# A change to a kernel

A Trainium2 kernel in raw Bass. Each change is traced through the code before it is run; then its result is given, and at the end why.

## The inputs

From the reference program:

~~~python
D_MODEL = 2048
BATCH = 1
SEQ = 256
DEPTH = 1
CHUNK = 64
Q_BLOCK = 128
EPS = 1e-6
SB_HEADS = 8
SB_HEAD_DIM = 128
SB_WIDTH = SB_HEADS * SB_HEAD_DIM
MLA_HEADS = 8
MLA_NOPE_DIM = 128
MLA_ROPE_DIM = 64
MLA_QK_DIM = MLA_NOPE_DIM + MLA_ROPE_DIM
MLA_V_DIM = 128
MLA_WIDTH = MLA_HEADS * MLA_V_DIM
Q_LORA_RANK = 512
KV_LORA_RANK = 256
ROPE_THETA = 10000.0
D_MIX = SB_WIDTH + MLA_WIDTH
IN_SPLITS = (SB_WIDTH, SB_WIDTH, SB_WIDTH, SB_WIDTH,
             Q_LORA_RANK, KV_LORA_RANK, MLA_ROPE_DIM, MLA_WIDTH)
D_IN = sum(IN_SPLITS)
N_META = 16
HEAD_DIM = 128
D_ATTN = D_MODEL // 2
ATTN_HEADS = D_ATTN // HEAD_DIM
POOL_WINDOWS = (2, 4, 8, 16)
N_POOL_GROUPS = len(POOL_WINDOWS)
D_POOL = D_MODEL // 2
POOL_GROUP_DIM = D_POOL // N_POOL_GROUPS
D_FF = 11 * D_MODEL // 4
CONV_WIDTH = 3
SPLIT_SIZES = (D_ATTN, D_ATTN, D_ATTN, ATTN_HEADS, D_POOL, D_MODEL, D_MODEL)
SPLIT_IDX = tuple(int(i) for i in np.cumsum(SPLIT_SIZES)[:-1])
D_IN_2 = sum(SPLIT_SIZES)
def setup_inputs(seed=0):
    out = dict(first_inputs(seed))
    for name, value in second_inputs(seed + 1).items():
        if name != "x":
            out[name + "_2"] = value
    return out
def setup_inputs(seed=0):
    import zlib
    import numpy as np
    out = dict(_drawn_inputs(seed))
    spreads = {}
    factors = {'q_norm_w': 6.258,
     'kv_norm_w': 3.954,
     'mix_pre_g_2': 3.861,
     'mix_post_g_2': 4.403,
     'ffn_pre_g_2': 3.787,
     'ffn_conv_b_2': 4.082,
     'ffn_post_g_2': 5.618}
    for name, (base, spread) in spreads.items():
        noise = np.random.default_rng([zlib.crc32(name.encode()), seed]).standard_normal(out[name].shape)
        drawn = base * np.exp(spread * noise) if base else spread * noise
        out[name] = __import__('jax').numpy.asarray(drawn.astype(out[name].dtype))
    for name, factor in factors.items():
        out[name] = (out[name] * factor).astype(out[name].dtype)
    return out
~~~

## The kernel

This version passes the check below. Parts that the changes do not touch are left out, as marked.

~~~python
from contextlib import ExitStack
import numpy as np
import concourse.bass as bass
from concourse import mybir
F32 = mybir.dt.float32
F32R = mybir.dt.float32r
I32 = mybir.dt.int32
ALU = mybir.AluOpType
ACT = mybir.ActivationFunctionType
AX = mybir.AxisListType
P = 128
D = 2048
SEQ = 256
META = 16
L2 = SEQ + META
HALO = 2
T0 = META - HALO
NQ = L2 - T0
KD = D // P
EPS = 1e-6
HEADS = 8
# ... lines 22 to 27 left out
QB = NQ // 3
KL = [T0 + QB * (i + 1) for i in range(3)]
POOL_W = (2, 4, 8, 16)
# ... lines 31 to 34 left out
C_ID, C_ONE, C_NTRI, C_NONE, C_ROT = 0, 128, 256, 384, 512
C_CAUSAL = 640
C_FREQ = C_CAUSAL + QB
C_EYE8 = C_FREQ + 1
C_ROWSEL = C_EYE8 + 8
C_COLMASK = C_ROWSEL + 128
# ... lines 41 to 43 left out
V_BQKV, V_BU, V_BGA, V_BGP = 94, 118, 126, 142
# ... lines 45 to 77 left out
PHASES = [
# ... lines 79 to 90 left out
    Phase("G", 3, [(1024, 1)] * 24),
    Phase("H", 4, [(1024, 1)] * 8),
    Phase("I0", 2, [(1024, 2)] * 8),
# ... lines 94 to 99 stand in the diff
        ph.first = first
        assert ph.iters == 1 or ph.n % RAW == 0
        per, ph.full = [0] * RAW, []
# ... lines 103 to 111 left out
class Steps:
    def __init__(self, eng, sem):
        self.eng, self.sem, self.base, self.n, self.it, self.stride = eng, sem, 0, 0, None, 0
    def mark(self, ins):
        self.n += 1
        ins.then_inc(self.sem, 1)
    def sync(self):
        if self.it is None:
            if self.base + self.n > 0:
                self.eng.wait_ge(self.sem, self.base + self.n)
        else:
            self.eng.wait_ge(self.sem, self.it * self.stride + (self.base + self.n))
    def loop(self, it, stride):
        self.base, self.n, self.it, self.stride = self.base + self.n, 0, it, stride
    def done(self, iters):
        assert self.n == self.stride, f"stride is {self.n}, not {self.stride}"
        self.base, self.n, self.it = self.base + iters * self.stride, 0, None
def build(nc, a, out):
    ph = plan()
    off = [(nc.sbuf_base + 63) // 64 * 64]
    end = nc.sbuf_usable_end
    def region(nbytes):
        o = off[0]
        off[0] += (nbytes + 31) // 32 * 32
        assert off[0] <= end, (off[0], end)
        return o
    def at(o, name, shape, dt=F32):
        return nc.alloc_sbuf_tensor_at(name, shape, dt, offset=o)
# ... lines 140 to 146 stand in the diff
    Y_REG = region(KD * L2 * 4)
    yT = at(Y_REG, "yT", [P, KD, L2])
    MB = KD * NQ * 4
    M_REG = region(2 * MB)
# ... lines 151 to 162 left out
    rstd = at(region(L2 * 4), "rstd", [P, L2])
    root = at(region(L2 * 4), "root", [P, L2])
    stat = at(region(24 * 4), "stat", [P, 24])
    nmx, den, rden = stat[:, 0:4], stat[:, 4:8], stat[:, 8:12]
    b_f = at(region(32), "b_f", [8, 1])
    bqs = at(region(32), "bqs", [P, HEADS])
    x_in = at(M_REG, "x_in", [P, 2, D])
    meta_in = at(M_REG + 2 * D * 4, "meta_in", [META, D])
# ... lines 171 to 176 stand in the diff
    gpost = at(H_REG, "gpost", [P, D])
    o_tok = at(H_REG + D * 4, "o_tok", [P, 2, D])
    def area(o, limit, *parts):
        r, o0 = [], o
        for name, shape, dt in parts:
            r.append(at(o, name, shape, dt))
            o += (int(np.prod(shape[1:])) * 4 + 31) // 32 * 32
        assert o - o0 <= limit, (parts[0][0], o - o0, limit)
        return r
# ... lines 186 to 200 left out
    uT, augR, augL, fz, fq, fk, fv, ones8, tf = area(
        M_REG, 2 * MB, ("uT", [P, HEADS, 16 + L2], F32), ("augR", [40, HEADS, L2], F32), ("augL", [40, NQ], F32),
        ("fz", [8, 3, L2], F32), ("fq", [P, NQ], F32), ("fk", [P, L2], F32), ("fv", [P, L2], F32),
        ("ones8", [40, L2], F32), ("tf", [P, 4, L2], F32))
    d_hi, d_lo = area(M_REG + HEADS * (16 + L2) * 4, 8704 + 1056 + 3264 + 1056 + 3 * 1088,
# ... lines 206 to 211 stand in the diff
    pt = nc.alloc_psum_tensor("pt", [P, 8, 512], F32)
    ident, ones = cst[:, C_ID:C_ID + P], cst[:, C_ONE:C_ONE + P]
    ntri, nones, rot = cst[:, C_NTRI:C_NTRI + P], cst[:, C_NONE:C_NONE + P], cst[:, C_ROT:C_ROT + P]
    L1T, QT, KT2 = slice(META, L2), slice(T0, L2), slice(0, L2)
    def number(p, it, j):
        return p.first + it * p.n + j
    with ExitStack() as ctx:
        def sem(name):
            return ctx.enter_context(nc.semaphore(name))
        def sems(prefix, names):
            return [sem(prefix + n) for n in names.split()]
        raw_in = [sem(f"raw_in{i}") for i in range(RAW)]
        hi_done, lo_done, used = sems("w_", "hi_done lo_done used")
        act_st, dve_st, pool_st = sems("steps_", "act dve pool")
# ... lines 226 to 232 stand in the diff
            "sb_", "ev eg rec sg z ln sp spm ex e w vt pv mo mh")
        mix_rdy = sem("mix_rdy")
        C_ev, C_eg, C_rec, C_sg, C_rot, C_t1, C_rope, C_s, C_vt, C_mx, C_p, C_pn, C_pt, C_pe, C_pv, C_mo, C_mh = sems(
            "mla_", "ev eg rec sg rot t1 rope s vt mx p pn pt pe pv mo mh")
        y_ev, y_acc, y_cp, y_t = sems("y_", "ev acc cp t")
# ... lines 238 to 247 stand in the diff
            w_in1 = a["w_in"][0].rearrange("(k p) n -> p k n", p=P)
            w_in2 = a["w_in_2"][0].rearrange("(k p) n -> p k n", p=P)
            w_up = a["w_ffn_up_2"][0].rearrange("(k p) (f n) -> p k f n", p=P, f=2)
            def load(p, it, j, *pieces):
                g = number(p, it, j)
                if p.first + j >= RAW:
                    sp.wait_ge(lo_done, g - RAW + 1)
                    sp.sem_inc(sp_turn, 1)
                s = (p.first + j) % RAW
                assert len(pieces) == p.sizes[j][1]
                for dst, src in pieces:
                    sp.dma_start(dst(raw[:, s, :]), src).then_inc(raw_in[s], 16)
# ... lines 260 to 313 left out
            ups(ph["Gb"], 0, 0, 0)
# ... lines 315 to 319 left out
                    ups(ph["G"], b, 12 * e + 8, b * 2 + (2 + e))
# ... lines 321 to 327 left out
            with sp.Fori(0, 2) as it:
                ffn_up(ph["I0"], it, 0, it)
            with sp.Fori(0, 10) as b:
# ... lines 331 to 349 stand in the diff
            def ma(out_, l, r, start, stop=False):
                return nc.tensor.matmul(out_, l, r, start=start, stop=stop, skip_group_check=True)
            tr = nc.tensor.transpose
            def group(p, it, j, k0, nk, tiles, acts, k_all, bank_free=None):
                pe.wait_ge(lo_done, number(p, it, j) + 1)
                s = (p.first + j) % SPL
                width = p.sizes[j][0] // nk
                def products(kk, tile):
                    dst, cols, tok, opens = tile
# ... lines 359 to 363 left out
                if bank_free:
                    for n, tile in enumerate(tiles):
                        bank_free(n)
                        for kk in range(nk):
                            last = products(kk, tile)
                else:
                    for kk in range(nk):
                        for tile in tiles:
                            last = products(kk, tile)
# ... lines 373 to 390 stand in the diff
            tr(pt[:, 6, 0:NV1], vrow[0:NV1, 0, :], cst[0:NV1, C_ID:C_ID + NV1])
            tr(pt[:, 6, NV1:NV], vrow[0:NV2, 1, :], cst[0:NV2, C_ID:C_ID + NV2])
            for i in range(4):
                last = tr(pt[:, 7, 88 * i:88 * i + 88], vrow[0:88, 2 + i, :], cst[0:88, C_ID:C_ID + 88])
            last.then_inc(vec_t, 1)
            pe.wait_ge(x_land, 16)
            for b in range(8):
# ... lines 398 to 401 left out
                for i in range(4):
                    k, t = 2 * b + i // 2, i % 2
                    last = tr(pt[:, b % 6, i * P:i * P + P], x_in[:, t, k * P:k * P + P], ident)
# ... lines 405 to 492 left out
            def mla_values(c):
                pe.wait_ge(C_pe, c + 1)
                pe.wait_ge(C_vt, c + 1)
                for x in range(2):
                    ma(pt[:, 6, 256 * x:256 * x + 256], cvt[:, 2 * x, :], cpt[:, x, 0:256], x == 0)
                    last = ma(pt[:, 6, 256 * x + 128:256 * x + 256], cvt[:, 2 * x + 1, :], cpt[:, x, 256:384], False, True)
                last.then_inc(C_pv, 1)
# ... lines 500 to 552 left out
            def y_square_sum(norm, tok):
                w = tok.stop - tok.start
                pe.wait_ge(y_ev, 4 * norm)
                pe.wait_ge(y_acc, 2 * norm)
                for i in range(4):
                    ma(pt[:, 0, 0:w], ones, yacc[:, i, 0:w], i == 0)
                for i in range(4):
                    last = ma(pt[:, 0, 0:w], ones, ysq[:, i, 0:w], False, i == 3)
                last.then_inc(sq_sum, 1)
            mla_values(2)
            mla_rope(3)
            pe.wait_ge(C_ev, 20)
# ... lines 565 to 578 stand in the diff
                    pe.wait_ge(y_ev, c - 1)
                for j in range(8):
                    out_chunk(ph["D"], c, j, full)
# ... lines 582 to 585 left out
            def fg_scores(h):
                pe.wait_ge(F_b, h * 4 + 4)
# ... lines 588 to 590 left out
                for i, (b, o0) in enumerate(((4, 0), (4, KL[0]), (5, 0))):
                    s_ = pt[0:QB, b, o0:o0 + KL[i]]
# ... lines 593 to 595 left out
                    last = ma(s_[:, KL[i] - QB:KL[i]], cst[0:QB, C_ID:C_ID + QB], cst[0:QB, C_CAUSAL:C_CAUSAL + QB],
# ... lines 597 to 645 left out
            for g in range(4):
                if g == 1:
                    pe.wait_ge(F_ar, HEADS)
                if g >= 2:
                    pe.wait_ge(p_r, g - 1)
                pe.wait_ge(p_d, g + 1)
# ... lines 652 to 659 stand in the diff
                    if j % 4 == 0:
                        pe.wait_ge(g_ev, c * 2 - 1 + j // 4)
# ... lines 662 to 681 left out
                    out_chunk(ph["H"], c, j, MT)
            y_square_sum(2, MT)
# ... lines 684 to 701 stand in the diff
                for e in range(2):
# ... lines 703 to 716 stand in the diff
                            ma(bank, a_hi[:, kk, ts], w_hi[:, s, cs], opens and kk == 0)
# ... lines 718 to 728 stand in the diff
            st = Steps(act, act_st)
            def hi(p, it, j):
                base, s, step = p.full[j]
                g = number(p, it, j)
                act.wait_ge(raw_in[s], base if p.iters == 1 else it * step + base)
                if p.first + j >= SPL:
                    act.wait_ge(used, g - SPL + 1)
                n = p.sizes[j][0]
                A(w_hi[:, (p.first + j) % SPL, 0:n], raw[:, s, 0:n], ACT.Copy).then_inc(hi_done, 1)
            def small(dst, src):
                act.dma_start(dst, src).then_inc(small_in, 16)
# ... lines 740 to 762 left out
            def ramp(p, norm, tok, g, split):
                for j in range(8):
                    if j >= split:
                        hi(p, 0, j)
                    prep(norm, 2 * j, tok, g)
                    prep(norm, 2 * j + 1, tok, g)
            def sqrt_mean(dst, src, n):
                return A(dst, src, ACT.Sqrt, scale=1.0 / n, bias=EPS_AP)
# ... lines 771 to 875 left out
            def y_chunk(p, norm, c, tok):
                w = tok.stop - tok.start
                b = 4 * (c % 2)
                act.wait_ge(used, number(p, c, 7) + 1)
                if c >= 2:
                    act.wait_ge(y_acc, 2 * (norm - 1) + c - 1)
# ... lines 882 to 886 left out
            for j in range(8):
                hi(ph["D"], 0, j)
# ... lines 889 to 895 stand in the diff
                    mla_mix(3)
# ... lines 897 to 904 left out
            act.wait_ge(sq_sum, 2)
            sqrt_mean(root[:, L1T], pt[:, 0, 0:SEQ], D).then_inc(root_s, 1)
# ... lines 907 to 960 left out
            def sigmoid(c, which):
                act.wait_ge(g_ev, c * 2 + (which + 1))
                for n in range(2):
                    i = A((gsa, gsp)[which][:, n, :], (gta, gtp)[which][:, n, :], ACT.Sigmoid,
                          bias=vec[:, bass.ds(c * 2 + ((V_BGA, V_BGP)[which] + n), 1)])
                i.then_inc(g_sg, 1)
            def mixed(c):
                act.wait_ge(g_m, c + 1)
                A(mix_hi[:, bass.ds(c * 2, 2), :], gta[:], ACT.Copy).then_inc(g_mh, 1)
# ... lines 970 to 976 stand in the diff
                if j >= 5:
# ... lines 978 to 984 left out
            for g in range(4):
                act.wait_ge(used, number(ph["K"], 0, g) + 1)
                for n in range(2):
# ... lines 988 to 995 stand in the diff
                    if j == 3:
# ... lines 997 to 1012 left out
            y_chunk(ph["H"], 2, 3, QT)
            for j in range(SPL):
                hi(ph["I0"], 0, j)
# ... lines 1016 to 1030 stand in the diff
                    act.wait_ge(i_act, i)
                for n in range(4):
                    t = i * 2 + ((n // 2) * KF + n % 2)
                    ins = A(cv[:, n, :], ab[:, n, HALO:NQ], ACT.Identity, bias=cvw[:, 3, bass.ds(t, 1)],
                            scale=cvw[:, 2, bass.ds(t, 1)])
                ins.then_inc(i_cb, 1)
            def gelu(i):
                act.wait_ge(i_cv, i + 1)
                A(ge[:], cv[:, 0:2, :], ACT.Gelu_apprx_tanh).then_inc(i_ge, 1)
# ... lines 1040 to 1046 left out
            with act.Fori(0, 10) as n:
                for e in range(2):
                    for j in range(8):
                        hi(ph["I"], n, 8 * e + j)
                        if j == 2:
# ... lines 1052 to 1079 stand in the diff
            st = Steps(dve, dve_st)
            def lo(p, it, j):
                s, t, n = (p.first + j) % RAW, (p.first + j) % SPL, p.sizes[j][0]
                dve.wait_ge(hi_done, number(p, it, j) + 1)
                V.tensor_tensor(w_lo[:, t, 0:n], raw[:, s, 0:n], w_hi[:, t, 0:n].bitcast(F32), ALU.subtract).then_inc(lo_done, 1)
            def stt(out_, in0, sc, in1, op0, op1):
                return V.scalar_tensor_tensor(out=out_, in0=in0, scalar=sc, in1=in1, op0=op0, op1=op1)
            def tt(out_, x, y, op):
                return V.tensor_tensor(out_, x, y, op)
# ... lines 1089 to 1209 left out
            def mla_mix(c):
                dve.wait_ge(C_mh, c + 1)
                tt(mix_lo[:, bass.ds(c * 2 + HEADS, 2), 0:SEQ], cmo[:], mix_hi[:, bass.ds(c * 2 + HEADS, 2), 0:SEQ].bitcast(F32),
                   ALU.subtract).then_inc(mix_rdy, 1)
            def mla_in(c):
                dve.wait_ge(used, number(ph["C"], c, 7) + 1)
# ... lines 1216 to 1219 left out
                tt(cg[:], two(0), bc(rstd[:, L1T], 2), ALU.mult).then_inc(C_ev, 1)
                tt(cqn[:], two(1), bc(r_q[:], 2), ALU.mult).then_inc(C_ev, 1)
# ... lines 1222 to 1228 stand in the diff
                        sb_result(HEADS - 1)
                        sb_mix(HEADS - 1)
                    else:
                        mla_result(c - 1)
                        mla_mix(c - 1)
                    dve.wait_ge(C_rot, c + 1)
                    st.mark(tt(cqrr[:], pt[:, 2, 256:512], sinT[:], ALU.mult))
                    dve.wait_ge(C_t1, c + 1)
                    st.sync()
                    tt(cqrr[:], cqrr[:], ct1[:], ALU.add).then_inc(C_rope, 1)
                if j == 3:
                    dve.wait_ge(C_eg, c + 1)
# ... lines 1241 to 1251 stand in the diff
                    for i, (x, o0, n) in enumerate(MLA_BLOCKS):
                        ins = V.tensor_scalar(cp[:, x, o0:o0 + n], cp[:, x, o0:o0 + n], rden[:, i:i + 1], None, ALU.mult)
                    ins.then_inc(C_pn, 1)
# ... lines 1255 to 1257 left out
            with dve.Fori(0, 2) as n:
                st.loop(n, 3)
                for j in range(8):
                    lo(ph["C"], n + 2, j)
                    mla_post(n + 1, j, False)
# ... lines 1263 to 1269 stand in the diff
                for j in range(8):
                    lo(ph["D"], c, j)
            def residual(norm, p, tok, g, gn):
                for j in range(SPL):
                    lo(p, 0, j)
                dve.wait_ge(root_s, 2 * norm)
                st.mark(V.reciprocal(rstd[:, tok], root[:, tok]))
                dve.wait_ge(y_cp, norm)
                st.sync()
                def scaled(k):
                    stt(yT[:, k, tok], yT[:, k, tok], vec[:, g + k:g + k + 1], rstd[:, tok], ALU.mult, ALU.mult).then_inc(y_t, 1)
                scaled(0)
                scaled(1)
                for k in range(KD):
                    if k % 2 == 0 and k // 2 >= SPL:
                        lo(p, 0, k // 2)
                    if k + 2 < KD:
                        scaled(k + 2)
                    prep_lo(k, KT2 if norm == 1 else tok, gn, norm)
# ... lines 1289 to 1343 left out
            with dve.Fori(0, HEADS - 2) as n:
                st.loop(n, 1)
                for j in range(8):
                    lo(ph["F"], n + 1, j)
                    if j == 2:
                        dve.wait_ge(used, number(ph["F"], n, 7) + 1)
# ... lines 1350 to 1370 stand in the diff
            def up_in(c, last_group):
                dve.wait_ge(used, last_group + 1)
                for i, (t_, s_) in enumerate(((gta, gsa), (gtp, gsp))):
                    dve.wait_ge(g_sg, c * 2 + (i + 1))
                    tt(t_[:], pt[:, 4 + 2 * i:6 + 2 * i, 0:NQ], s_[:], ALU.mult).then_inc(g_t, 1)
            def mixed(c):
                dve.wait_ge(g_mh, c + 1)
                tt(mix_lo[:, bass.ds(c * 2, 2), :], gta[:], mix_hi[:, bass.ds(c * 2, 2), :].bitcast(F32), ALU.subtract).then_inc(g_mr, 1)
# ... lines 1379 to 1390 left out
            tt(att_lo[:, HEADS - 1, :], pt[:, 7, 0:NQ], att_hi[:, HEADS - 1, :].bitcast(F32), ALU.subtract).then_inc(F_ar, 1)
            gate_in(ph["Ga"], 0, 7, 1)
            for g in range(4):
                dve.wait_ge(p_kh, g + 1)
                for n in range(2):
                    i = stt(pool_lo[:, 2 * g + n, :], pt[:, 4 + 2 * (g % 2) + n, 0:NQ],
# ... lines 1397 to 1404 stand in the diff
                    if j == 2:
# ... lines 1406 to 1425 left out
            def up_out(i, last_group, e):
                dve.wait_ge(used, last_group + 1)
                if not (isinstance(i, int) and i == 0):
                    dve.wait_ge(i_cv, i)
                tt(ab[:], pt[:, 4 * e:4 * e + 4, 0:NQ], bc(rstd[:, QT], 4), ALU.mult).then_inc(i_ev, 1)
            def conv(i):
                dve.wait_ge(i_cb, i + 1)
                for tap in (1, 0):
                    for n in range(4):
                        t = i * 2 + ((n // 2) * KF + n % 2)
                        ins = stt(cv[:, n, :], ab[:, n, tap:tap + SEQ], cvw[:, tap, bass.ds(t, 1)], cv[:, n, :], ALU.mult, ALU.add)
                    if tap:
# ... lines 1438 to 1451 stand in the diff
                st.loop(n, 2)
                for e in range(2):
                    for j in range(8):
                        lo(ph["I"], n, 8 * e + j)
                        if j == 2:
                            up_out(n * 2 + (1 + e), number(ph["I"], n, 8 * e - 1), 1 - e)
# ... lines 1458 to 1494 stand in the diff
                pool.wait_ge(A_sp, h + 1)
                diagonal(spz).then_inc(A_spm, 1)
                pool.wait_ge(A_e, h + 1)
                diagonal(aw).then_inc(A_w, 1)
            with pool.Fori(0, HEADS // 2) as c:
                pool.wait_ge(C_ev, c * 5 + 3)
# ... lines 1501 to 1507 stand in the diff
                        pool.wait_ge(y_acc, 2 * (norm - 1) + 1)
                    G.tensor_tensor(yacc[:, :, 0:w], yacc[:, :, 0:w], ysq[:, :, 0:w], ALU.add).then_inc(y_acc, 1)
# ... lines 1510 to 1553 stand in the diff
          "ffn_post_g_2"]
def kernel(**inputs):
# ... lines 1556 to 1571 left out
~~~

## The check

Each version is built for the chip and then run in the instruction-level simulator with its race detector on. The run must end, and the outputs must be finite and agree with the reference within bounds. A version can fail by a data race, a semaphore race, a deadlock, NaN or inf, wrong values, a read of memory that it has not written, or a refusal by the build. The simulator fills memory that was never written with NaN and refuses most reads of bytes that still belong to an earlier tile.

## Change 1, to the kernel above

~~~diff
--- before.py
+++ after.py
@@ -94,6 +94,8 @@
     Phase("I", 10, [(1024, 2)] * 16),
     Phase("J", 11, [(1024, 1)] * 8),
 ]
+ROW_MAJOR = [(kk, half) for kk in range(4) for half in range(2)]
+HALF_MAJOR = [(kk, half) for half in range(2) for kk in range(4)]
 def plan():
     first, filled = 0, [0] * RAW
     for ph in PHASES:
@@ -140,7 +142,8 @@
     raw = at(region(RAW * GROUP * 4), "raw", [P, RAW, GROUP])
     w_hi = at(region(SPL * GROUP * 4), "w_hi", [P, SPL, GROUP], F32R)
     w_lo = at(region(SPL * GROUP * 4), "w_lo", [P, SPL, GROUP], F32R)
-    xT = at(region(KD * L2 * 4), "xT", [P, KD, L2])
+    X_REG = region(KD * L2 * 4)
+    xT = at(X_REG, "xT", [P, KD, L2])
     H_REG = region(2 * KD * L2 * 4)
     h_hi = at(H_REG, "h_hi", [P, KD, L2], F32R)
     h_lo = at(H_REG + KD * L2 * 4, "h_lo", [P, KD, L2], F32R)
@@ -171,6 +174,7 @@
     vrow = at(M_REG + 3 * D * 4, "vrow", [P, 6, P])
     pos_i = at(M_REG + 3 * D * 4 + 6 * P * 4, "pos_i", [P, SEQ], I32)
     pos_f = at(M_REG + 3 * D * 4 + 6 * P * 4 + SEQ * 4, "pos_f", [P, SEQ])
+    junk = at(X_REG, "junk", [P, 2, 1024])
     r_q = at(region(SEQ * 4), "r_q", [P, SEQ])
     r_kv = at(region(SEQ * 4), "r_kv", [P, SEQ])
     r_tok = at(Y_REG, "r_tok", [P, 2, D])
@@ -206,6 +210,8 @@
                       ("d_hi", [P, HEADS, NQ], F32R), ("d_lo", [P, HEADS, NQ], F32R))
     fpt, fvt, fp = area(POOL_REG, 2 * AB, ("fpt", [P, 6, QB], F32), ("fvt", [P, 3, P], F32), ("fp", [QB, sum(KL)], F32))
     gsa, gsp, gta, gtp = area(Y_REG, KD * L2 * 4, *[(n, [P, 2, NQ], F32) for n in ("gsa", "gsp", "gta", "gtp")])
+    wsum, = area(Y_REG, 4 * 2 * NQ * 4, ("wsum", [P, 2, 2, L2], F32))
+    pdiff, = area(Y_REG + 4 * 2 * NQ * 4, KD * L2 * 4 - 4 * 2 * NQ * 4, ("pdiff", [P, 4, 2, NQ], F32))
     actT, ab, cv, ge, a_hi, a_lo = area(
         M_REG, 2 * MB + 4 * AB, ("actT", [P, KF, SEQ], F32), ("ab", [P, 4, NQ], F32), ("cv", [P, 4, SEQ], F32),
         ("ge", [P, 2, SEQ], F32), ("a_hi", [P, 4, SEQ], F32R), ("a_lo", [P, 4, SEQ], F32R))
@@ -226,7 +232,7 @@
         sp_turn = sem("sp_turn")
         small_in, x_land, meta_land, pos_land, gpost_land, out_land = sems("in_", "small x meta pos gpost out")
         vec_t, vec_ev, x_t, x_ev_d, x_ev_a = sems("start_", "vec_t vec_ev x_t x_ev_d x_ev_a")
-        x_new, h_hi_s, h_rdy, sq_rdy, sq_sum, root_s, rstd_s = sems("norm_", "x_new h_hi h_rdy sq sum root rstd")
+        x_new, h_hi_s, h_rdy, sq_rdy, sq_acc, sq_sum, root_s = sems("norm_", "x_new h_hi h_rdy sq acc sum root")
         lat_ev, lat_sq, lat_hi_s, lat_rdy, lat_sum, lat_root, tab_r, tab_f, kr_c, kr_done = sems(
             "lat_", "ev sq hi rdy sum root tab_r tab_f kr_c kr_done")
         A_ev, A_eg, A_rec, A_sg, A_z, A_ln, A_sp, A_spm, A_ex, A_e, A_w, A_vt, A_pv, A_mo, A_mh = sems(
@@ -238,10 +244,10 @@
         F_ev, F_b, F_s, F_vt, F_mx, F_p, F_pn, F_pt, F_pa, F_pd, F_pv, F_ah, F_ar = sems(
             "fg_", "ev b s vt mx p pn pt pa pd pv ah ar")
         E_x, E_e, E_sp, E_aug, E_pad = sems("forget_", "x e sp aug pad")
-        p_s, p_t, p_h, p_d, p_kh, p_r = sems("pool_", "s t h d kh r")
+        p_t, p_h, p_d, p_kh, p_r = sems("pool_", "t h d kh r")
         g_ev, g_sg, g_t, g_m, g_mh, g_mr = sems("mixer_", "ev sg t m mh mr")
-        i_ev, i_cb, i_cv, i_ge, i_act, i_rt, i_re = sems("up_", "ev cb cv ge act rt re")
-        j_hi, j_a, j_y, j_sq, j_rt, j_t, j_o = sems("down_", "hi a y sq root t o")
+        i_ev, i_cb, i_cv, i_ge, i_act, i_rt, i_re, i_rd = sems("up_", "ev cb cv ge act rt re rd")
+        j_hi, j_a, j_y, j_sq, j_b, j_rt, j_r, j_t, j_od, j_op = sems("down_", "hi a y sq b root r t od op")
         block = ctx.enter_context(nc.Block())
         @block.sync
         def _(sp):
@@ -331,19 +337,20 @@
                 for e in range(2):
                     ffn_up(ph["I"], b, 8 * e, b * 2 + (2 + e))
             wd = a["w_ffn_down_2"][0]
-            def down(it):
-                for j in range(8):
-                    load(ph["J"], it, j, (lambda r: r, wd[bass.ds(it * 512 + (j // 2) * P, P),
-                                                          (j % 2) * 1024:(j % 2) * 1024 + 1024]))
-            with sp.Fori(0, 11) as it:
-                down(it)
+            def down(it, order):
+                for j, (kk, half) in enumerate(order):
+                    load(ph["J"], it, j, (lambda r: r, wd[bass.ds(it * 512 + kk * P, P), half * 1024:half * 1024 + 1024]))
+            with sp.Fori(0, 10) as it:
+                down(it, ROW_MAJOR)
+            down(10, HALF_MAJOR)
             sp.wait_ge(used, ph["J"].first)
             sp.dma_start(gpost[:], a["ffn_post_g_2"][0].partition_broadcast(P)).then_inc(gpost_land, 16)
             outv = out[0].rearrange("(t p) n -> p t n", p=P)
-            for i in range(4):
-                sp.wait_ge(j_o, i + 1)
-                t, c = i // 2, i % 2
-                sp.dma_start(outv[:, t, c * 1024:c * 1024 + 1024], o_tok[:, t, c * 1024:c * 1024 + 1024]).then_inc(out_land, 16)
+            for t in range(2):
+                for half, rdy in ((1, j_od), (0, j_op)):
+                    sp.wait_ge(rdy, t + 1)
+                    cs = slice(half * 1024, half * 1024 + 1024)
+                    sp.dma_start(outv[:, t, cs], o_tok[:, t, cs]).then_inc(out_land, 16)
             sp.wait_ge(out_land, 64)
         @block.tensor
         def _(pe):
@@ -373,18 +380,12 @@
                 last.then_inc(used, 1)
             def cut(c):
                 return lambda w: w[:, c:c + P]
-            def square_sum(norm, k, tok, width):
-                pe.wait_ge(sq_rdy, KD * norm + k + 1)
-                return ma(pt[:, 7, 0:width], ones, yT[:, k, tok], k == 0, k == KD - 1)
-            def ramp(p, norm, tiles, tok, width, after=None):
+            def ramp(p, norm, tiles, tok, width):
                 for j in range(8):
                     pe.wait_ge(h_rdy, KD * norm + 2 * j + 2)
                     group(p, 0, j, 2 * j, 2, tiles, H, KD)
-                    square_sum(norm, 2 * j, tok, width)
-                    last = square_sum(norm, 2 * j + 1, tok, width)
-                    if after:
-                        after(j)
-                last.then_inc(sq_sum, 1)
+                pe.wait_ge(sq_acc, norm + 1)
+                ma(pt[:, 7, 0:width], ones, yT[:, 0, tok], True, True).then_inc(sq_sum, 1)
             H, MIX, ATT, POOL = (h_hi, h_lo), (mix_hi, mix_lo), (att_hi, att_lo), (pool_hi, pool_lo)
             full = slice(0, SEQ)
             pe.wait_ge(small_in, 16 * NSMALL)
@@ -565,14 +566,14 @@
             pe.wait_ge(C_rope, 4)
             for j in range(8):
                 if j == 6:
+                    mla_values(3)
                     pe.wait_ge(mix_rdy, 11)
                 if j == 7:
-                    mla_values(3)
                     pe.wait_ge(mix_rdy, 12)
                 out_chunk(ph["D"], 0, j, full)
-                if j == 2:
+                if j == 1:
                     mla_scores(3)
-                if j == 5:
+                if j == 4:
                     mla_turn(3)
             for c in range(1, 4):
                 if c >= 2:
@@ -652,8 +653,9 @@
                 b = 4 + 2 * (g % 2)
                 group(ph["K"], 0, g, 0, 2, [(pt[:, b + n, 0:NQ], cut(n * P), slice(0, NQ), True) for n in range(2)],
                       (d_hi[:, 2 * g:2 * g + 2, :], d_lo[:, 2 * g:2 * g + 2, :]), 2)
-            pe.wait_ge(p_r, 4)
             for j in range(4):
+                if j % 2 == 0:
+                    pe.wait_ge(p_r, 3 + j // 2)
                 up_group(ph["Gb"], 0, 0, j)
             def pair(p, it, j0, c):
                 for j in range(8):
@@ -684,18 +686,20 @@
             def up_tiles(e):
                 return [(pt[:, 4 * e + n, 0:NQ], cut(n * P), QT, True) for n in range(4)]
             def residual_turn(j):
-                if j >= 2:
-                    pe.wait_ge(i_re, j - 1)
+                if j == 3:
+                    pe.wait_ge(root_s, 5)
+                if j >= 4:
+                    pe.wait_ge((i_re, i_rd)[j % 2], j // 2 - 1)
                 for i in range(4):
                     k, t = 2 * j + i // 2, i % 2
-                    last = tr(pt[:, 4 + j % 2, (2 * t + i // 2) * P:(2 * t + i // 2 + 1) * P],
+                    last = tr(pt[:, 4 + j % 4, (2 * t + i // 2) * P:(2 * t + i // 2 + 1) * P],
                               xT[:, k, META + t * P:META + t * P + P], ident)
                 last.then_inc(i_rt, 1)
             ramp(ph["I0"], 2, up_tiles(0), QT, NQ)
             for j in range(8):
                 residual_turn(j)
-            pe.wait_ge(i_re, 8)
-            pe.wait_ge(root_s, 5)
+            pe.wait_ge(i_re, 4)
+            pe.wait_ge(i_rd, 4)
             for j in range(8):
                 group(ph["I0"], 1, j, 2 * j, 2, up_tiles(1), H, KD)
             with pe.Fori(0, 10) as n:
@@ -703,14 +707,15 @@
                     pe.wait_ge(i_ev, n * 2 + (1 + e))
                     for j in range(8):
                         group(ph["I"], n, 8 * e + j, 2 * j, 2, up_tiles(e), H, KD)
-            def down(it, opens, closes):
-                for j in range(8):
-                    kk, half = j // 2, j % 2
+            def down(it, order, opens, closes):
+                for j, (kk, half) in enumerate(order):
                     pe.wait_ge(lo_done, number(ph["J"], it, j) + 1)
                     if half == 0:
                         pe.wait_ge(j_a, it * 4 + (kk + 1))
                     s = (ph["J"].first + j) % SPL
                     for t in range(2):
+                        if opens and j == 0:
+                            pe.wait_ge(i_ev, 21 + t)
                         for c in range(2):
                             bank = pt[:, 4 * t + 2 * half + c, :]
                             ts, cs = slice(t * P, t * P + P), slice(c * 512, c * 512 + 512)
@@ -718,11 +723,10 @@
                             ma(bank, a_hi[:, kk, ts], w_lo[:, s, cs], False)
                             last = ma(bank, a_lo[:, kk, ts], w_hi[:, s, cs], False, closes and kk == 3)
                     last.then_inc(used, 1)
-            pe.wait_ge(i_ev, 22)
-            down(0, True, False)
+            down(0, ROW_MAJOR, True, False)
             with pe.Fori(0, 9) as n:
-                down(n + 1, False, False)
-            down(10, False, True)
+                down(n + 1, ROW_MAJOR, False, False)
+            down(10, HALF_MAJOR, False, True)
         @block.scalar
         def _(act):
             A = nc.scalar.activation
@@ -889,7 +893,7 @@
                 if j == 2:
                     mla_mix(2)
                     mla_gate(3)
-                if j == 5:
+                if j == 4:
                     mla_exp(3)
                 if j == 7:
                     mla_turned(3)
@@ -970,7 +974,7 @@
             def pool_hi_part(g):
                 act.wait_ge(F_s, HEADS)
                 act.wait_ge(p_t, g + 1)
-                A(d_hi[:, 2 * g:2 * g + 2, :], tf[:, 2 * ((g + 1) % 2):2 * ((g + 1) % 2) + 2, 0:NQ], ACT.Copy).then_inc(p_h, 1)
+                A(d_hi[:, 2 * g:2 * g + 2, :], pdiff[:, g], ACT.Copy).then_inc(p_h, 1)
             for j in range(8):
                 hi(ph["Ga"], 0, j)
                 fg_post(HEADS - 1, j, True)
@@ -988,8 +992,7 @@
                     i = A(pool_hi[:, 2 * g + n, :], pt[:, 4 + 2 * (g % 2) + n, 0:NQ], ACT.Copy,
                           scale=vec[:, V_PSC + 2 * g + n:V_PSC + 2 * g + n + 1])
                 i.then_inc(p_kh, 1)
-            for j in range(4):
-                hi(ph["Gb"], 0, j)
+                hi(ph["Gb"], 0, g)
             def pair(p, it, j0, c):
                 for j in range(12):
                     hi(p, it, j0 + j)
@@ -1016,15 +1019,15 @@
             act.wait_ge(sq_sum, 4)
             sqrt_mean(root[:, QT], pt[:, 0, 0:NQ], D).then_inc(root_s, 1)
             ramp(ph["I0"], 2, QT, V_FPRE, SPL)
-            for j in range(8):
-                if j % 2 == 0:
-                    hi(ph["I0"], 1, j // 2)
-                if j == 1:
-                    act.wait_ge(sq_sum, 5)
-                    sqrt_mean(root[:, QT], pt[:, 7, 0:NQ], D).then_inc(root_s, 1)
+            hi(ph["I0"], 1, 0)
+            act.wait_ge(sq_sum, 5)
+            sqrt_mean(root[:, QT], pt[:, 7, 0:NQ], D).then_inc(root_s, 1)
+            for j in range(0, 8, 2):
                 act.wait_ge(i_rt, j + 1)
-                A(r_tok[:, :, 256 * j:256 * j + 256], pt[:, 4 + j % 2, :].rearrange("p (t c) -> p t c", t=2),
+                A(r_tok[:, :, 256 * j:256 * j + 256], pt[:, 4 + j % 4, :].rearrange("p (t c) -> p t c", t=2),
                   ACT.Copy).then_inc(i_re, 1)
+                if j < 6:
+                    hi(ph["I0"], 1, j // 2 + 1)
             def conv_tap2(i):
                 act.wait_ge(i_ev, i + 1)
                 if not (isinstance(i, int) and i == 0):
@@ -1052,28 +1055,46 @@
                             conv_tap2(n * 2 + (1 + e))
                         if j == 5:
                             gelu(n * 2 + (1 + e))
+            def a_hi_part(it, kk):
+                A(a_hi[:, kk, :], actT[:, bass.ds(it * 4 + kk, 1), :].rearrange("p o t -> p (o t)"), ACT.Copy).then_inc(j_hi, 1)
             def down(it, post):
-                if post:
-                    conv_tap2(21)
                 for j in range(8):
                     if j % 2 == 0:
-                        A(a_hi[:, j // 2, :], actT[:, bass.ds(it * 4 + j // 2, 1), :].rearrange("p o t -> p (o t)"),
-                          ACT.Copy).then_inc(j_hi, 1)
+                        a_hi_part(it, j // 2)
                     hi(ph["J"], it, j)
-                    if post and j == 1:
+                    if post and j == 2:
+                        conv_tap2(21)
+                    if post and j == 5:
                         gelu(21)
             act.wait_ge(i_act, 20)
             down(0, True)
+            with act.Fori(0, 9) as n:
+                down(n + 1, False)
             act.wait_ge(i_act, 22)
-            with act.Fori(0, 10) as n:
-                down(n + 1, False)
+            for j in range(8):
+                hi(ph["J"], 10, j)
+                if j < 4:
+                    a_hi_part(10, j)
+            def out_square(t, half):
+                A(junk[:, t, :].rearrange("p (c n) -> p c n", c=2), pt[:, 4 * t + 2 * half:4 * t + 2 * half + 2, :], ACT.Square,
+                  accum_out=stat[:, 12 + 2 * t + half:13 + 2 * t + half]).then_inc(j_sq, 1)
+            act.wait_ge(used, ph["J"].first + 84)
+            for t in range(2):
+                out_square(t, 0)
+            st.mark(A(stat[:, 16:17], stat[:, 20:21], ACT.Sqrt))
             act.wait_ge(used, ph["J"].first + 88)
+            out_square(0, 1)
+            act.wait_ge(j_y, 1)
+            out_square(1, 1)
+            st.sync()
             for t in range(2):
-                A(o_tok[:, t, :].rearrange("p (c n) -> p c n", c=4), pt[:, 4 * t:4 * t + 4, :], ACT.Square,
-                  accum_out=stat[:, 12 + t:13 + t]).then_inc(j_sq, 1)
+                act.wait_ge(j_sq, 3 + t)
+                act.wait_ge(j_b, 2)
+                A(stat[:, 16 + t:17 + t], stat[:, 13 + 2 * t:14 + 2 * t], ACT.Sqrt, scale=1.0 / D,
+                  bias=stat[:, 18 + t:19 + t]).then_inc(j_rt, 1)
             for t in range(2):
-                act.wait_ge(j_sq, t + 1)
-                sqrt_mean(stat[:, 14 + t:15 + t], stat[:, 12 + t:13 + t], D).then_inc(j_rt, 1)
+                act.wait_ge(j_r, t + 1)
+                A(o_tok[:, t, 0:1024], o_tok[:, t, 0:1024], ACT.Copy, scale=stat[:, 22 + t:23 + t]).then_inc(j_t, 1)
         @block.vector
         def _(dve):
             V = nc.vector
@@ -1222,7 +1243,7 @@
                 tt(cqr[:], pt[:, 2, 0:SEQ], r_q[:], ALU.mult).then_inc(C_ev, 1)
                 tt(ckv[:, 0, :, :], two(3), bc(r_kv[:], 2), ALU.mult).then_inc(C_ev, 1)
                 tt(ckv[:, 1, :, :], two(7), bc(r_kv[:], 2), ALU.mult).then_inc(C_ev, 1)
-            def mla_post(c, j, first):
+            def mla_post(c, j, first, early=0):
                 if j == 2:
                     mla_in(c)
                     if first:
@@ -1241,11 +1262,11 @@
                     st.mark(V.tensor_scalar(csg[:], csg[:], 1.0, None, ALU.add))
                     st.sync()
                     V.reciprocal(csg[:], csg[:]).then_inc(C_rec, 1)
-                if j == 5:
+                if j == 5 - early:
                     dve.wait_ge(C_s, c + 1)
                     for i, (x, o0, n) in enumerate(MLA_BLOCKS):
                         V.tensor_reduce(nmx[:, i:i + 1], pt[:, 4 + x, o0:o0 + n], AX.X, ALU.max, negate=True).then_inc(C_mx, 1)
-                if j == 6:
+                if j == 6 - early:
                     dve.wait_ge(C_p, c * 4 + 4)
                     st.mark(V.reciprocal(rden, den))
                     st.sync()
@@ -1263,7 +1284,7 @@
             st.done(2)
             for j in range(8):
                 lo(ph["D"], 0, j)
-                mla_post(3, j, False)
+                mla_post(3, j, False, 1)
             mla_result(3)
             mla_mix(3)
             for c in range(1, 4):
@@ -1350,21 +1371,9 @@
                     fg_post(n + 1, j)
             st.done(HEADS - 2)
             def pool_diff(g):
-                w = POOL_W[g]
-                s_, t_ = (tf[:, 2 * (g % 2):2 * (g % 2) + 2, :], tf[:, 2 * ((g + 1) % 2):2 * ((g + 1) % 2) + 2, 0:NQ])
-                u = uT[:, 2 * g:2 * g + 2, 16 + T0:16 + L2]
-                dve.wait_ge(p_s, g + 1)
-                for n in range(2):
-                    i = stt(t_[:, n, :], s_[:, n, QT], 1.0 / w, u[:, n, :], ALU.mult, ALU.subtract)
-                if w > T0 + 1:
-                    st.mark(i)
-                    st.sync()
-                    for n in range(2):
-                        i = stt(t_[:, n, 0:1], s_[:, n, T0:T0 + 1], 1.0 / (T0 + 1), u[:, n, 0:1], ALU.mult, ALU.subtract)
-                i.then_inc(p_t, 1)
                 dve.wait_ge(F_s, HEADS)
                 dve.wait_ge(p_h, g + 1)
-                tt(d_lo[:, 2 * g:2 * g + 2, :], t_, d_hi[:, 2 * g:2 * g + 2, :].bitcast(F32), ALU.subtract).then_inc(p_d, 1)
+                tt(d_lo[:, 2 * g:2 * g + 2, :], pdiff[:, g], d_hi[:, 2 * g:2 * g + 2, :].bitcast(F32), ALU.subtract).then_inc(p_d, 1)
             def gate_in(p, it, j, which):
                 dve.wait_ge(used, number(p, it, j) + 1)
                 tt((gta, gtp)[which][:], pt[:, 2 * which:2 * which + 2, 0:NQ], bc(rstd[:, QT], 2), ALU.mult).then_inc(g_ev, 1)
@@ -1397,8 +1406,7 @@
                             vec[:, V_PSC + 2 * g + n:V_PSC + 2 * g + n + 1], pool_hi[:, 2 * g + n, :].bitcast(F32),
                             ALU.mult, ALU.subtract)
                 i.then_inc(p_r, 1)
-            for j in range(4):
-                lo(ph["Gb"], 0, j)
+                lo(ph["Gb"], 0, g)
             def pair(p, it, j0, c, before):
                 for j in range(12):
                     lo(p, it, j0 + j)
@@ -1438,14 +1446,19 @@
                         st.mark(ins)
                         st.sync()
                 ins.then_inc(i_cv, 1)
-            for j in range(8):
+            lo(ph["I0"], 1, 0)
+            dve.wait_ge(root_s, 5)
+            st.mark(V.reciprocal(rstd[:, QT], root[:, QT]))
+            for j in range(1, 8, 2):
+                dve.wait_ge(i_rt, j + 1)
+                V.tensor_copy(r_tok[:, :, 256 * j:256 * j + 256],
+                              pt[:, 4 + j % 4, :].rearrange("p (t c) -> p t c", t=2)).then_inc(i_rd, 1)
+                if j < 7:
+                    lo(ph["I0"], 1, j // 2 + 1)
+            st.sync()
+            up_out(0, number(ph["I0"], 0, 7), 0)
+            for j in range(4, 8):
                 lo(ph["I0"], 1, j)
-                if j == 0:
-                    dve.wait_ge(root_s, 5)
-                    st.mark(V.reciprocal(rstd[:, QT], root[:, QT]))
-                    st.sync()
-                if j == 3:
-                    up_out(0, number(ph["I0"], 0, 7), 0)
                 if j == 4:
                     conv(0)
             with dve.Fori(0, 10) as n:
@@ -1458,37 +1471,68 @@
                         if j == 3:
                             conv(n * 2 + (1 + e))
             st.done(10)
+            def a_lo_part(it, kk):
+                dve.wait_ge(j_hi, it * 4 + (kk + 1))
+                tt(a_lo[:, kk, :], actT[:, bass.ds(it * 4 + kk, 1), :].rearrange("p o t -> p (o t)"),
+                   a_hi[:, kk, :].bitcast(F32), ALU.subtract).then_inc(j_a, 1)
             def down(it, post):
                 for j in range(8):
                     if j % 2 == 0:
-                        dve.wait_ge(j_hi, it * 4 + (j // 2 + 1))
-                        tt(a_lo[:, j // 2, :], actT[:, bass.ds(it * 4 + j // 2, 1), :].rearrange("p o t -> p (o t)"),
-                           a_hi[:, j // 2, :].bitcast(F32), ALU.subtract).then_inc(j_a, 1)
+                        a_lo_part(it, j // 2)
                     lo(ph["J"], it, j)
-                    if post and j == 0:
+                    if post and j == 2:
+                        up_out(21, ph["J"].first - 1, 1)
+                    if post and j == 3:
                         conv(21)
-            up_out(21, ph["J"].first - 1, 1)
             down(0, True)
-            with dve.Fori(0, 10) as n:
+            with dve.Fori(0, 9) as n:
                 down(n + 1, False)
+            for j in range(8):
+                lo(ph["J"], 10, j)
+                if j < 4:
+                    a_lo_part(10, j)
+            def weighted(t, half):
+                cs = slice(half * 1024, half * 1024 + 1024)
+                return tt(o_tok[:, t, cs], pt[:, 4 * t + 2 * half:4 * t + 2 * half + 2, :].rearrange("p b n -> p (b n)"), gpost[:, cs],
+                          ALU.mult)
             dve.wait_ge(gpost_land, 16)
             for t in range(2):
+                dve.wait_ge(j_sq, t + 1)
+                V.tensor_scalar(stat[:, 18 + t:19 + t], stat[:, 12 + 2 * t:13 + 2 * t], 1.0 / D, EPS, ALU.mult, ALU.add).then_inc(j_b, 1)
+                st.mark(weighted(t, 0))
+            dve.wait_ge(used, ph["J"].first + 88)
+            weighted(1, 1).then_inc(j_y, 1)
+            dve.wait_ge(j_sq, 3)
+            st.mark(weighted(0, 1))
+            st.sync()
+            dve.wait_ge(j_y, 1)
+            for t in range(2):
+                cs = slice(1024, 2048)
                 dve.wait_ge(j_rt, t + 1)
-                st.mark(V.reciprocal(stat[:, 16 + t:17 + t], stat[:, 14 + t:15 + t]))
-                st.sync()
-                for c in range(2):
-                    half = slice(c * 1024, c * 1024 + 1024)
-                    stt(o_tok[:, t, half], pt[:, 4 * t + 2 * c:4 * t + 2 * c + 2, :].rearrange("p b n -> p (b n)"),
-                        stat[:, 16 + t:17 + t], gpost[:, half], ALU.mult, ALU.mult).then_inc(j_t, 1)
+                V.reciprocal(stat[:, 22 + t:23 + t], stat[:, 16 + t:17 + t]).then_inc(j_r, 1)
+                dve.wait_ge(j_r, t + 1)
+                stt(o_tok[:, t, cs], o_tok[:, t, cs], stat[:, 22 + t:23 + t], r_tok[:, t, cs], ALU.mult, ALU.add).then_inc(j_od, 1)
         @block.gpsimd
         def _(pool):
             G = nc.gpsimd
+            st = Steps(pool, pool_st)
+            def square_sum(norm, k, tok):
+                pool.wait_ge(sq_rdy, KD * norm + k + 1)
+                if k > 1:
+                    st.sync()
+                i = G.tensor_tensor(yT[:, 0, tok], yT[:, 0, tok], yT[:, k, tok], ALU.add)
+                if k < KD - 1:
+                    st.mark(i)
+                else:
+                    i.then_inc(sq_acc, 1)
             def diagonal(m):
                 v = m[:].rearrange("p (i t) -> p i t", i=3)
                 for i in (0, 2):
                     r = G.affine_select(out=v[:, i, :], in_=v[:, i, :], compare_op=ALU.is_gt, fill=0.0, base=0,
                                         pattern=[[1, P]], channel_multiplier=-1)
                 return r
+            for k in range(1, KD):
+                square_sum(0, k, L1T)
             for h in range(HEADS):
                 pool.wait_ge(A_rec, h + 1)
                 G.tensor_tensor(sgate[:], qkvg[:, 3, :], egate[:], ALU.mult).then_inc(A_sg, 1)
@@ -1501,7 +1545,7 @@
                 G.tensor_tensor(ct1[:], cqr[:], cosT[:], ALU.mult).then_inc(C_t1, 1)
                 pool.wait_ge(C_rec, c + 1)
                 G.tensor_tensor(csg[:], cg[:], csg[:], ALU.mult).then_inc(C_sg, 1)
-            def residual(norm, tok, w):
+            def residual(norm, tok, w, sq_tok):
                 for c in (1, 2):
                     pool.wait_ge(y_ev, 4 * (norm - 1) + c + 1)
                     if c == 2:
@@ -1510,44 +1554,46 @@
                 for k in range(KD):
                     pool.wait_ge(y_t, KD * (norm - 1) + k + 1)
                     G.tensor_tensor(xT[:, k, tok], xT[:, k, tok], yT[:, k, tok], ALU.add).then_inc(x_new, 1)
-            residual(1, L1T, SEQ)
-            for k in range(1):
-                G.memset(augR[:], 0.0)
-                G.memset(augL[:], 0.0)
-                G.memset(uT[:, :, 0:16], 0.0)
-                G.memset(ones8[:], 1.0).then_inc(pool_st, 1)
-            pool.wait_ge(pool_st, 1)
+                    if k >= 3:
+                        square_sum(norm, k - 2, sq_tok)
+                for k in (KD - 2, KD - 1):
+                    square_sum(norm, k, sq_tok)
+            residual(1, L1T, SEQ, KT2)
+            G.memset(augR[:], 0.0)
+            G.memset(augL[:], 0.0)
+            G.memset(uT[:, :, 0:16], 0.0)
+            st.mark(G.memset(ones8[:], 1.0))
+            st.sync()
             G.memset(augL[0:8, :], 1.0)
             for h in range(HEADS):
                 i = G.tensor_scalar(augR[32:40, h, :], ones8[32:40, :], cst[32:40, C_EYE8 + h:C_EYE8 + h + 1], None, ALU.mult)
             i.then_inc(E_pad, 1)
-            halves = (tf[:, 0:2, :], tf[:, 2:4, :])
-            pool.wait_ge(F_b, 4 * HEADS)
-            n = 1
             for g, w in enumerate(POOL_W):
-                if g:
-                    pool.wait_ge(p_d, g)
+                pool.wait_ge(F_b, 4 * (2 * g + 2))
                 src = uT[:, 2 * g:2 * g + 2, :]
-                G.tensor_tensor(halves[0], src[:, :, 16:16 + L2], src[:, :, 15:15 + L2], ALU.add).then_inc(pool_st if w > 2 else p_s, 1)
-                n += w > 2
+                st.mark(G.tensor_tensor(wsum[:, 0], src[:, :, 16:16 + L2], src[:, :, 15:15 + L2], ALU.add))
                 k, i = 2, 0
                 while k < w:
-                    pool.wait_ge(pool_st, n)
-                    r = G.tensor_tensor(halves[1 - i][:, :, k:L2], halves[i][:, :, k:L2], halves[i][:, :, 0:L2 - k], ALU.add)
+                    st.sync()
+                    st.mark(G.tensor_tensor(wsum[:, 1 - i, :, k:L2], wsum[:, i, :, k:L2], wsum[:, i, :, 0:L2 - k], ALU.add))
                     k, i = 2 * k, 1 - i
-                    r.then_inc(pool_st if k < w else p_s, 1)
-                    n += k < w
+                st.sync()
+                st.mark(G.tensor_scalar(pdiff[:, g], wsum[:, i, :, QT], 1.0 / w, None, ALU.mult))
+                st.sync()
+                if w > T0 + 1:
+                    st.mark(G.tensor_scalar(pdiff[:, g, :, 0:1], wsum[:, i, :, T0:T0 + 1], 1.0 / (T0 + 1), None, ALU.mult))
+                    st.sync()
+                G.tensor_tensor(pdiff[:, g], pdiff[:, g], src[:, :, 16 + T0:16 + L2], ALU.subtract).then_inc(p_t, 1)
             with pool.Fori(0, 8) as c:
                 pool.wait_ge(g_t, c * 2 + 2)
                 G.tensor_tensor(gta[:], gta[:], gtp[:], ALU.add).then_inc(g_m, 1)
-            residual(2, QT, NQ)
+            residual(2, QT, NQ, QT)
             with pool.Fori(0, 22) as i:
                 pool.wait_ge(i_ge, i + 1)
                 G.tensor_tensor(actT[:, bass.ds(i * 2, 2), :], ge[:], cv[:, 2:4, :], ALU.mult).then_inc(i_act, 1)
-            for i in range(4):
-                pool.wait_ge(j_t, i + 1)
-                t, half = i // 2, slice(i % 2 * 1024, i % 2 * 1024 + 1024)
-                G.tensor_tensor(o_tok[:, t, half], o_tok[:, t, half], r_tok[:, t, half], ALU.add).then_inc(j_o, 1)
+            for t in range(2):
+                pool.wait_ge(j_t, t + 1)
+                G.tensor_tensor(o_tok[:, t, 0:1024], o_tok[:, t, 0:1024], r_tok[:, t, 0:1024], ALU.add).then_inc(j_op, 1)
 INPUTS = ["x", "positions", "pre_norm_w", "w_in", "q_norm_w", "w_q_up", "kv_norm_w", "w_kv_up", "w_out", "post_norm_w",
           "meta_tokens_2", "mix_pre_g_2", "w_in_2", "b_in_2", "w_attn_o_2", "pool_w_2", "pool_scale_2", "w_pool_o_2",
           "w_out_2", "mix_post_g_2", "ffn_pre_g_2", "w_ffn_up_2", "ffn_conv_w_2", "ffn_conv_b_2", "w_ffn_down_2",
~~~

### Trace

1. Hunks in order.
   - Tables ROW_MAJOR and HALF_MAJOR.
   - X_REG named; `junk` laid over xT.
   - `wsum` and `pdiff` laid in Y_REG.
   - Semaphores sq_acc, i_rd, j_b, j_r, j_od, j_op added; rstd_s, p_s, j_o dropped.
   - SP: last down trip half-major; output waits on j_od/j_op.
   - PE: `ramp` does one ones-matmul on yT[:, 0].
   - PE, phase D: scores, turn and values of mla 3 move earlier.
   - PE, Gb: split p_r wait.
   - PE: residual_turn over banks 4-7; down(0) waits i_ev 21 and 22.
   - ACT: same moves, plus the tail with out_square, a dummy Sqrt on stat col 20, and Copy by scale.
   - DVE: pool_diff shortened, r_tok odd copies, tail `weighted`.
   - Pool: square_sum, pool windows, half of the final add.

2. Square sums. Pool waits `sq_rdy >= KD*norm+k+1`, and for k>1 syncs its own previous add. k=1 needs sq_rdy 2, covering chunks 0 and 1. k=15 gives sq_acc, and PE waits norm+1. Does Pool starve x_new in residual(1)? At k=3 it awaits the square of chunk 1, whose x_new was given earlier. A `hi` in the ACT ramp needs `used` of a group SPL earlier, whose DVE input needs only earlier chunks. No cycle.

3. Pool sums. L2=272, T0=14, NQ=258. wsum is 2*2*272*4=4352 bytes; pdiff is 4*2064=8256 bytes from Y_REG+8256, within the 9152 limit. `area` pads each gate tile from 2064 to 2080, so gtp spans 6240 to 8304 and shares 48 bytes with pdiff[:, 0]. Are these ordered? The printed gtp write, `gate_in(ph["Ga"], 0, 7, 1)`, sits on DVE after the head 7 attention lines. pool_diff(0), which waits p_h, should precede it, though its call is not printed. wsum also shares bytes 4160 to 4352 with gta, and holds gsa and gsp. The first gate_in for gta and the first sigmoid are left out, so this stays an open risk.

4. Window arithmetic. w=2 uses wsum[0]. w=8 reads wsum[1] columns 0 and 1 unwritten by it, but those bytes hold finite yT squares and reach only columns 4 and 5. For w=16, column 14 uses wsum[0][14] and [6]; [6] uses [6] and [2] of the 4-sum, all valid. The first output column divides by 15. Steps are each synced. yT's last norm-1 reader is the ones-matmul, and F_b evictions need the root from it.

5. uT is taken at F_b 8, 16, 24, 32, two heads each; fg_scores uses four F_b per head. This agrees. pdiff goes p_t, then ACT d_hi, p_h, DVE d_lo, p_d.

6. Phase D. `mla_values(3)` now precedes the mix_rdy 11 wait and writes bank 6, which mla_result(2) reads. It waits C_pe 4, given by ACT at j=7, after ACT's mla_mix(2) at j=2, which follows the c=2 result. Ordered. Liveness: PE at j=6 needs ACT past hi(D,0,7), whose slot needs group 7-SPL, already done for SPL of 2 or more. exp at j=4 needs maxima from DVE at j=4, which need scores after group 1. The turn needs C_pn from DVE j=5. All advance.

7. Gb. Group K g=2 uses banks 4,5 and g=3 banks 6,7. Waits are p_r 3 at j=0 and 4 at j=2. If groups 0,1 are attention and 2,3 pool, as up_in's banks suggest, this closes.

8. residual_turn. j=3 writes bank 7 after root_s 5. j=4 waits i_re 1 (bank 4), j=5 i_rd 1, j=6 i_re 2, j=7 i_rd 2. ACT does hi 0..3 and DVE lo 0..3 then 4..7. r_tok overwrites yT only after the ones-matmul. The group waits i_re 4 and i_rd 4. Closed.

9. down(0). i=20 is read from banks 0-3 giving i_ev 21; i=21 from 4-7 giving 22. PE t=0 and t=1 wait exactly these. DVE reaches up_out(21) after lo 2, so hi 2 must not need J's group 0; that needs SPL of at least 3. SPL is left out; the four early `hi` of I0 suggest 4.

10. Last trip. a_hi_part(10,j) follows hi(J,10,j), which with SPL=4 waits for J group 76+j. a_hi[j] was last read by group 73+2j: 73, 75, 77, 79 against 76, 77, 78, 79. It fits exactly. Trips 0..9 read blocks to 39, covered by i_act 20; trip 10 follows i_act 22.

11. Tail. used +84 closes half 0 (banks 0,1,4,5) while PE writes 2,3,6,7. ACT squares (0,1) while DVE reads banks 6,7; then j_y and j_sq 3 swap them. No shared bank. Bias 18+t is sum0/D+EPS after j_b 2, and Sqrt adds sum1/D. Both reciprocals wait j_rt, both users j_r, and st.sync covers `weighted`. j_od and j_op reach 2.

12. Two doubts. out_square(0,1) rewrites junk[:, 0] after out_square(0,0) with no wait on j_sq. The Trainium skill gives ScalarE a strict FIFO queue, and the content is never read, but the code elsewhere syncs such a rewrite (stat col 16). Also `stat[:, 20:21]` has no printed writer; its result is overwritten after st.sync. The initialising lines, if any, are left out.

13. Nothing printed gives a certain fault. The riskiest accesses are wsum over gta, the junk rewrite and stat col 20. The new bank 6 write is closed by C_pe through `mla_mix(2)`. The forecast is a pass with real doubt, a data race being next.

Verdict before the run: it passes the check (chance of passing: 60 in 100).

### Result

The version read memory that it had not written, or went out of bounds.

~~~text
RuntimeError: Attempt to read data for sbuf tensor wsum_128 (id: 85) accessed memory that's potentially conflicting with
  - yT_55 (line 141, 
~~~

## Trying a fix

Step 4 found it: for w=8, `wsum[1]` columns 0 and 1, refused because their bytes still belong to `yT_55` (line 141 is yT's; wsum's line is cut). Each sum can start at 2k-2. Steps 3 and 12's neighbouring doubts are mended too.

~~~diff
--- before.py
+++ after.py
@@ -210,7 +210,7 @@
                       ("d_hi", [P, HEADS, NQ], F32R), ("d_lo", [P, HEADS, NQ], F32R))
     fpt, fvt, fp = area(POOL_REG, 2 * AB, ("fpt", [P, 6, QB], F32), ("fvt", [P, 3, P], F32), ("fp", [QB, sum(KL)], F32))
-    gsa, gsp, gta, gtp = area(Y_REG, KD * L2 * 4, *[(n, [P, 2, NQ], F32) for n in ("gsa", "gsp", "gta", "gtp")])
-    wsum, = area(Y_REG, 4 * 2 * NQ * 4, ("wsum", [P, 2, 2, L2], F32))
-    pdiff, = area(Y_REG + 4 * 2 * NQ * 4, KD * L2 * 4 - 4 * 2 * NQ * 4, ("pdiff", [P, 4, 2, NQ], F32))
+    gta, gsa, gsp, gtp = area(Y_REG, KD * L2 * 4, *[(n, [P, 2, NQ], F32) for n in ("gta", "gsa", "gsp", "gtp")])
+    wsum, = area(Y_REG + 4160, 4352, ("wsum", [P, 2, 2, L2], F32))
+    pdiff, = area(Y_REG + 8512, KD * L2 * 4 - 8512, ("pdiff", [P, 4, 2, NQ], F32))
     actT, ab, cv, ge, a_hi, a_lo = area(
         M_REG, 2 * MB + 4 * AB, ("actT", [P, KF, SEQ], F32), ("ab", [P, 4, NQ], F32), ("cv", [P, 4, SEQ], F32),
@@ -1082,5 +1082,6 @@
             for t in range(2):
                 out_square(t, 0)
-            st.mark(A(stat[:, 16:17], stat[:, 20:21], ACT.Sqrt))
+            act.wait_ge(j_sq, 2)
+            st.mark(A(stat[:, 16:17], stat[:, 12:13], ACT.Sqrt))
             act.wait_ge(used, ph["J"].first + 88)
             out_square(0, 1)
@@ -1576,5 +1577,6 @@
                 while k < w:
                     st.sync()
-                    st.mark(G.tensor_tensor(wsum[:, 1 - i, :, k:L2], wsum[:, i, :, k:L2], wsum[:, i, :, 0:L2 - k], ALU.add))
+                    st.mark(G.tensor_tensor(wsum[:, 1 - i, :, 2 * k - 2:L2], wsum[:, i, :, 2 * k - 2:L2],
+                                            wsum[:, i, :, k - 2:L2 - k], ALU.add))
                     k, i = 2 * k, 1 - i
                 st.sync()
~~~

The sums start at columns 0, 2, 6 and 14, so every operand column is written, and QT starts at 14. `wsum` takes bytes 4160 to 8512, over gsp and gtp only, and `pdiff` ends at 16768 of 17408. The wait on `j_sq` orders junk and gives the dummy Sqrt a written input. Left-out lines of phases D and Ga keep some risk of a hidden second fault. Chance of passing: 77 in 100.

The patched version passed the check.

The patched version passed in the simulator; it was not run on a chip. By the code, starting at `2 * k - 2` alone removes the refused read. The moved `wsum` lies over gsp and gtp only among the gate tiles: it still lies over `yT`, so the move is not what removed the refusal. Line 141 of the message is the `return` line of the helper `at`, which lays many tensors; the name `yT_55` is what identifies `yT`. Reordering the gate tiles, moving `wsum` and `pdiff`, the `j_sq` wait and the new dummy Sqrt input were not tested alone, so their need is unproven; doubts about left-out lines prompted them, except the `junk` rewrite. The wait adds order: that Sqrt now follows both squares. Clearing `wsum` first would also serve.

## Why change 1 failed

The rule comes from the check: most reads of bytes that still belong to an earlier tile are refused, even when the result is discarded.

The passing kernel kept these sums in `tf`. There `pool_diff(0)` wrote `t_`, columns 0 to 257 of the second half, and Pool waited for `p_d` before the later windows. Moving the difference to `pdiff` removed that write.

By arithmetic, the leftovers reach columns 4 and 5, then 12 and 13 for w=16. Output starts at `T0`, column 14, and the adds are elementwise, so a chip's results would be unharmed (not run).

On a chip. Only the checker objects to this; by the code and the pages no harm to the result on a chip follows (not run).

The trace in hindsight. Step 4 reached the exact read: "w=8 reads wsum[1] columns 0 and 1 unwritten by it". It then closed the matter because the bytes were finite and missed the output. That settles the values, but the stated check refuses the access itself.

Step 13's "Nothing printed gives a certain fault" is false for the same reason. Its list of the riskiest accesses names `wsum` over `gta` but leaves out `wsum` over `yT`, the pair that was refused.

The failing run does not settle the doubts of steps 3 and 12. The patched version changes those lines together with the slices, so whether the checker would object to the `junk` rewrite stays untested.

To carry over. When a ping-pong buffer moves onto another tensor's bytes, list the columns each half has written under its new name and compare them with every read slice, even those whose results are discarded. Check too whether a removed consumer used to write the missing columns.
